# A change to a kernel

A Trainium2 kernel in raw Bass. Each change is traced through the code before it is run; then its result is given, and at the end why.

## The inputs

From the reference program:

~~~python
D_MODEL = 1024
BATCH = 1
SEQ = 512
DEPTH = 2
N_MEM = 256
HEAD_DIM = 64
N_MEM_HEADS = 4
MEM_WIDTH = N_MEM_HEADS * HEAD_DIM
CONV_WIDTH = D_MODEL - MEM_WIDTH
CONV_K = 3
N_Q_HEADS = CONV_WIDTH // HEAD_DIM
N_KV_HEADS = 4
GROUP = N_Q_HEADS // N_KV_HEADS
Q_WIDTH = N_Q_HEADS * HEAD_DIM
KV_WIDTH = N_KV_HEADS * HEAD_DIM
A_PROJ = 3 * CONV_WIDTH + MEM_WIDTH
B_PROJ = Q_WIDTH + MEM_WIDTH
WINDOW = 128
BLOCK = 128
REL_BUCKETS = 32
REL_MAX_DIST = 128
D_FF = ((8 * D_MODEL + 3 * 256 - 1) // (3 * 256)) * 256
N_A = DEPTH // 2
N_B = DEPTH - N_A
EPS = 1e-5
DEPTH_2 = 1
NSA_HEADS = 8
NSA_KV_GROUPS = 2
NSA_HEAD_DIM = 64
NSA_WIDTH = NSA_HEADS * NSA_HEAD_DIM
NSA_KV_WIDTH = NSA_KV_GROUPS * NSA_HEAD_DIM
CMP_LEN = 32
CMP_STRIDE = 16
CMP_HIDDEN = 256
SEL_BLOCK = 64
SEL_TOPN = 16
WINDOW_2 = 512
Q_BLOCK = 128
ROPE_THETA = 500000.0
ROPE_DIM = NSA_HEAD_DIM // 4
RET_HEADS = 4
RET_QK_DIM = 128
RET_V_DIM = 256
RET_QK_WIDTH = RET_HEADS * RET_QK_DIM
RET_CHUNK = 128
def setup_inputs(seed=0):
    out = dict(first_inputs(seed))
    for name, value in second_inputs(seed + 1).items():
        if name != "x":
            out[name + "_2"] = value
    return out
def setup_inputs(seed=0):
    import zlib
    import numpy as np
    out = dict(_drawn_inputs(seed))
    spreads = {}
    factors = {'kv_norm': 4.045,
     'b_sinks': 6.336,
     'mem_norm': 7.334,
     'b_nsa_gate_2': 8.0,
     'cmp_pe_k_2': 64.0,
     'cmp_pe_v_2': 8.0}
    for name, (base, spread) in spreads.items():
        noise = np.random.default_rng([zlib.crc32(name.encode()), seed]).standard_normal(out[name].shape)
        drawn = base * np.exp(spread * noise) if base else spread * noise
        out[name] = __import__('jax').numpy.asarray(drawn.astype(out[name].dtype))
    for name, factor in factors.items():
        out[name] = (out[name] * factor).astype(out[name].dtype)
    return out
~~~

## The kernel

This version passes the check below. Parts that the changes do not touch are left out, as marked.

~~~python
import math
import concourse.bass as bass
import numpy as np
from concourse import mybir
F32 = mybir.dt.float32
R32 = mybir.dt.float32r
BF16 = mybir.dt.bfloat16
ACT = mybir.ActivationFunctionType
ALU = mybir.AluOpType
AX = mybir.AxisListType
P = 128
S = 512
D = 1024
KT = D // P
NMEM = 256
HD = 64
# ... lines 17 to 20 left out
CT = 6
RAW = 4
SLOT = HALF * P
# ... lines 24 to 42 left out
N_Q0 = 100
N_KV1 = 103
# ... lines 45 to 47 left out
N_FFN1 = 124
N_DOWN1 = 168
N_SECOND = 184
N_GATE = 194
N_RET = 195
N_ZN = 211
# ... lines 54 to 56 left out
N_FIN = 255
# ... lines 58 to 61 left out
FIRST_TILES = [6, 7, 0, 1, 2]
LATE_TILES = [3, 4, 5]
NCMP = 31
CLEN = 32
CSTRIDE = 16
GH = 4
# ... lines 68 to 72 left out
def out_index(n):
    return n if n <= N_DOWN0 else n - 8 if n <= N_DOWN1 else n - 16
def build(nc, a, out):
    K1 = 1024
    ROW = 2 * K1
# ... lines 78 to 80 left out
    main = [(base + ROW - 1) // ROW * ROW]
    first_row = main[0]
    g0 = (limit - 2 * FT * ROW) // ROW * ROW
    rest = [g0 + 2 * FT * ROW]
    def at(name, shape, dtype, offset):
        return nc.alloc_sbuf_tensor_at(name, shape, dtype, offset=offset)
    def sb(region, name, shape, dtype=F32):
        size = int(np.prod(shape[1:])) * (2 if dtype == BF16 else 4)
        t = at(name, shape, dtype, region[0])
        region[0] += (size + 31) // 32 * 32
        return t
# ... lines 92 to 94 left out
    raw = sb(main, "raw", [P, RAW, SLOT])
    w_hi = sb(main, "w_hi", [P, 2, SLOT], R32)
    w_lo = sb(main, "w_lo", [P, 2, SLOT], R32)
    tmp_at = main[0]
    tmp = sb(main, "tmp", [P, 4, S])
    rstd = sb(main, "rstd", [P, S])
    diag_at = main[0]
    diag_hi = sb(main, "diag_hi", [P, TB, P], R32)
    acc_at = main[0]
    acc = sb(main, "acc", [P, S])
    mk1_at = main[0]
    mk1 = sb(main, "mk1", [P, 2, NMEM])
    mv1 = sb(main, "mv1", [P, 2, NMEM])
    acc2 = sb(main, "acc2", [P, S])
    ahead = sb(main, "ahead", [P, S], BF16)
    ones_r = sb(main, "ones_r", [P, P], R32)
# ... lines 111 to 117 stand in the diff
    gains = sb(rest, "gains", [P, 8, KT])
    conv_w = sb(rest, "conv_w", [P, CT, 3])
# ... lines 120 to 122 left out
    kc = sb(rest, "kc", [P, 2 * NCMP])
# ... lines 124 to 178 left out
    qn = at("qn", [P, GH, S], F32, g0)
    ks = at("ks", [P, S], F32, g0 + 8 * K1)
    kw = at("kw", [P, S], F32, g0 + 10 * K1)
    windows = [at(f"windows{i}", [P, CLEN // 2, 2 * NCMP], F32, g0 + (12 + 8 * i) * K1) for i in range(2)]
    p_n = at("p_n", [P, 2, GH, S], F32, g0 + 12 * K1)
# ... lines 184 to 190 left out
    oa = at("oa", [P, GH, S], F32, g0 + 40 * K1)
    gate_rows = at("gate_rows", [2 * GW, 24], F32, g0 + 46 * K1)
# ... lines 193 to 199 stand in the diff
    vr = at("vr", [P, TB, RH * RDV], F32, g0 + 72 * K1)
    ya_hi = at("ya_hi", [P, GH, S], R32, g0)
    ya_lo = at("ya_lo", [P, GH, S], R32, g0 + 8 * K1)
# ... lines 203 to 217 left out
    ps = nc.alloc_psum_tensor("ps", [P, 8, S], F32)
    def sem(name):
        return nc.alloc_semaphore(name)
    raw_in = [sem(f"raw_in{i}") for i in range(RAW)]
    x_in = [sem(f"x_in{i}") for i in range(KT)]
    mem_in = sem("mem_in")
# ... lines 224 to 229 stand in the diff
    w_hi_ready = sem("w_hi_ready")
    w_lo_ready = sem("w_lo_ready")
    blk_done = sem("blk_done")
    lin_read = sem("lin_read")
# ... lines 234 to 246 left out
    a_lo_ready = sem("a_lo_ready")
    mem_hi_ready = sem("mem_hi_ready")
    mem_lo_ready = sem("mem_lo_ready")
    conv_step = sem("conv_step")
# ... lines 251 to 264 left out
    ym_lo_ready = sem("ym_lo_ready")
# ... lines 266 to 316 left out
    cmp_gelu = sem("cmp_gelu")
    cmp_turned = sem("cmp_turned")
# ... lines 319 to 324 stand in the diff
    gate_mm = sem("gate_mm")
    gate_ready = sem("gate_ready")
# ... lines 327 to 331 left out
    cm_pT = sem("cm_pT")
# ... lines 333 to 369 left out
        bank, at = SW_PLACE[s][g]
# ... lines 371 to 375 left out
    def late_width(n):
        return len(FIRST_TILES) * P if N_OUT1 <= n < N_OUT2 else len(LATE_TILES) * P if N_OUT2 <= n < N_FFN1 else KT * P
    NS = 16
    NS_FIRST, RT_FIRST = N_RET, N_ZN + 1
# ... lines 380 to 386 left out
    ROPE = {N_SECOND: (0, kcr[:]), **{N_SECOND + 4 + t: (0, qn[:, t, :]) for t in range(GH)},
# ... lines 388 to 394 left out
    ROPES, TURNS = sorted(ROPE), sorted(TURN)
# ... lines 396 to 424 left out
    def bank_of(n):
# ... lines 426 to 431 left out
        if n < N_QM1:
# ... lines 433 to 439 stand in the diff
            def load(n, slot, src, w):
                sp.wait_ge(w_lo_ready, n - (RAW - 1))
                sp.dma_start(raw[:, slot, 0:w], src).then_inc(raw_in[slot], 16)
            mid = KT * P // 2
            sp.dma_start(gains[:], a["gains"]).then_inc(gains_in, 16)
            for n in range(2):
                sp.dma_start(raw[:, n, 0:mid], a["w8"][n][:, 0:mid]).then_inc(first_in[n], 16)
            for k in range(1, KT):
                sp.dma_start(x[:, k, :], a["xT"][:, k, :]).then_inc(x_in[k], 16)
                if k == 3:
                    for n in range(2):
                        sp.dma_start(raw[:, n, mid:KT * P], a["w8"][n][:, mid:KT * P]).then_inc(raw_in[n], 16)
            for n in range(2, RAW):
                sp.dma_start(raw[:, n, 0:KT * P], a["w8"][n]).then_inc(raw_in[n], 16)
# ... lines 454 to 460 left out
            for dst, src in ((w2, "cmp_w2"), (masks, "masks")):
                sp.dma_start(dst[:], a[src]).then_inc(small2_in, 16)
# ... lines 463 to 470 left out
            for n in range(N_QM1, N_OUT1):
                load(n, n % RAW, a["w8"][n - N_QM1 + N_DOWN0], KT * P)
                if n == N_QM1 + 3:
                    sp.wait_ge(lin_read, out_index(N_QM1))
# ... lines 475 to 489 left out
            for n in range(N_SECOND, N_GATE):
                if n == N_SECOND + RAW:
                    sp.wait_ge(lin_read, out_index(N_SECOND))
# ... lines 493 to 503 left out
            with sp.Fori(0, (N_ZR - N_MA) // RAW, 1) as i:
                for j in (0, 2):
                    load(i * RAW + (N_MA + j), (N_MA + j) % RAW, a["w8b"][i * 2 + (B_MA + j // 2)], KT * P)
                    load(i * RAW + (N_MA + j + 1), (N_MA + j + 1) % RAW, a["w_nsa_o"][i * 2 + j // 2], GH * P)
# ... lines 508 to 510 left out
            sp.wait_ge(zl_ready, GH + KT)
# ... lines 512 to 517 left out
            sp.wait_ge(out_done, 16 * 2 * TB)
        @block.gpsimd
# ... lines 520 to 525 stand in the diff
                pool.memset(acc[:], 0.0).then_inc(acc_ready, 1)
                pool.wait_ge(acc_ready, SQUARES * v + 1)
# ... lines 528 to 534 left out
            def power(v, tiles=TB):
                pool.wait_ge(norm_var, v + 1)
                pool.wait_ge(half_ready, 1)
                pool.tensor_tensor(rs[:, 0:tiles], var[:, 0:tiles], half[:, 0:tiles], ALU.pow)\
# ... lines 539 to 570 left out
                pool.wait_ge(acc2_ready, k + 1)
                pool.tensor_tensor(acc2[:], acc2[:], sq2[:, k % 2, :], ALU.add).then_inc(acc2_ready, 1)
# ... lines 573 to 578 stand in the diff
                pool.wait_ge(lin_read, out_index(n) + 1)
                pool.tensor_tensor(dst, strip_of(n), (rope_n, rope_r)[kind][:, 0, :], ALU.mult)\
# ... lines 581 to 595 left out
        def _(act):
            act.dma_start(x[:, 0, :], a["xT"][:, 0, :]).then_inc(x_in[0], 16)
            def split(n, w, slot=None, raw_slot=None, count=None):
                slot = n % 2 if slot is None else slot
                raw_slot = n % RAW if raw_slot is None else raw_slot
                act.wait_ge(raw_in[raw_slot], 16 * (n // RAW + 1) if count is None else count)
                if not isinstance(n, int) or n >= 2:
                    act.wait_ge(blk_done, n - 1)
                act.activation(w_hi[:, slot, 0:w], raw[:, raw_slot, 0:w], ACT.Copy)\
                    .then_inc(w_hi_ready, 1)
            def square(v, k, slot, src, cols=S, first=False):
# ... lines 607 to 611 left out
                act.activation(sq[:, slot, 0:cols], src, ACT.Square).then_inc(sq_ready, 1)
# ... lines 613 to 615 left out
            def spread(v, dst, cols=S):
                act.wait_ge(norm_spread, v + 1)
                act.activation(dst, ps[:, stat_bank, 0:cols], ACT.Copy).then_inc(rstd_ready, 1)
# ... lines 619 to 641 left out
            def mem_evac(layer, t, r):
# ... lines 643 to 646 left out
                act.activation(pT[:, r, 1, :], ps[:, 7, :], ACT.Copy).then_inc(mem_pT1, 1)
            def mem_out(layer, t):
                act.wait_ge(mem_pv, 2 * layer + t + 1)
                dst = ym_hi[:, t, :] if layer else y_hi[:, CT + t, :]
                act.activation(dst, ps[:, mem_out_bank[layer], :], ACT.Copy).then_inc(ym_hi_ready, 1)
            act.wait_ge(ones_ready, 1)
            act.activation(half[:], ones[:, 0:TB], ACT.Copy, scale=-0.5).then_inc(half_ready, 1)
            mid = KT * P // 2
            def first_half(n):
                act.wait_ge(first_in[n], 16)
                act.activation(w_hi[:, n, 0:mid], raw[:, n, 0:mid], ACT.Copy).then_inc(first_hi, 1)
            def second_half(n):
                act.wait_ge(raw_in[n], 16)
                act.activation(w_hi[:, n, mid:KT * P], raw[:, n, mid:KT * P], ACT.Copy).then_inc(w_hi_ready, 1)
# ... lines 661 to 670 left out
            act.wait_ge(raw_in[2], 16)
            act.activation(third_hi[:], raw[:, 2, 0:KT * P], ACT.Copy).then_inc(w_hi_ready, 1)
# ... lines 673 to 682 left out
            def conv_out(i):
                act.wait_ge(conv_step, 5 * i + 5)
                act.activation(y_hi[:, i, :], y_s[:], ACT.Copy).then_inc(yc_hi_ready, 1)
            for n in range(N_QM0, N_OUT0 + 1):
# ... lines 687 to 702 left out
                if n == 4:
                    act.wait_ge(table_mm, 1)
                    act.activation(table[:], ps[0:12, 6, 0:NREL], ACT.Copy, scale=-1.0).then_inc(table_ready, 1)
                    act.wait_ge(small_in, 16 * 4)
                    act.activation(sinks[:], sinks[:], ACT.Copy, scale=-1.0).then_inc(sinks_ready, 1)
                if n == 3:
                    spread(V_MIX0, rstd[:])
                if n in (3, 4, 5):
                    for k in ((0, 1, 2, 3), (4, 5), (6, 7))[n - 3]:
                        square(V_MEM, k, k % 2, memx[:, k, :], NMEM, first=k < 2)
# ... lines 713 to 717 left out
                    mem_out(0, MEM_AT[0][n - MEM_LAG[0]])
            act.wait_ge(table_ready, 1)
# ... lines 720 to 726 stand in the diff
                    for j in range(2):
                        n = i * 4 + (n0 + 2 * j)
# ... lines 729 to 731 left out
                        count = (i + (r0 + 1 + j)) * 16
                        m = i * 2 + j
                        if first and j == 0:
                            split(n + 2, w, 0, 2, count)
                            spread(v, rstd[:])
                            split(n + 3, w, 1, 3, count)
# ... lines 738 to 742 left out
                        act.activation(g_hi[:, m, :], tmp[:, 2 * j + 1, :], ACT.Copy).then_inc(g_hi_ready, 1)
# ... lines 744 to 749 left out
            def down(n0, q0, v, g, r0):
                def body(i, first=False, last=False):
                    for j in range(2):
                        n = i * 4 + (n0 + 2 * j)
                        w = KT * P if last and j else SLOT
                        count = (i + (r0 + 1 + (1 if j else 0))) * 16
# ... lines 756 to 765 left out
            act.wait_ge(lin_read, out_index(N_QM1))
# ... lines 767 to 777 left out
            def sw_evac(u, s):
# ... lines 779 to 781 left out
                tiles = sw_unit(u)[2] // P
                act.activation(pT_sw[s][:, 0:tiles, :], ps[:, 6:6 + tiles, 0:GROUP * P], ACT.Copy)\
                    .then_inc(sw_pT, 1)
            def sw_out(u):
                hp, b, _, _ = sw_unit(u)
                act.wait_ge(sw_pv, u + 1)
                act.activation(y_hi[:, GROUP * hp:GROUP * hp + GROUP, b * P:(b + 1) * P],
                               ps[:, 1, 0:GROUP * P].rearrange("p (g t) -> p g t", g=GROUP),
                               ACT.Copy).then_inc(ys_hi_ready, 1)
# ... lines 791 to 816 left out
            act.wait_ge(lin_read, out_index(N_SECOND))
            act.dma_start(rope_n[:], a["rope"][0]).then_inc(rope_in, 16)
            act.dma_start(rope_r[:], a["rope"][1]).then_inc(rope_in, 16)
            def ns_exps(u):
                keys = ns_unit(u)[3]
                for j in range(GH):
                    act.wait_ge(ns_max, GH * u + j + 1)
# ... lines 824 to 826 left out
            def ns_normalise(u):
                keys = ns_unit(u)[3]
                act.wait_ge(ns_den, 2 * u + 2)
                act.wait_ge(ns_exp, GH * u + GH)
# ... lines 831 to 833 left out
            def ns_evac(u, js):
                b, jp, br, keys = ns_unit(u)
                if u:
                    act.wait_ge(ns_pv, u)
                for j in js:
                    act.wait_ge(ns_turned, GH * u + j + 1)
                    act.activation(pT_n[:, 0:b + 1, j * P:(j + 1) * P],
                                   ps[:, 6 + j % 2, 0:keys].rearrange("p (c t) -> p c t", t=P), ACT.Copy)\
                        .then_inc(ns_pTa, 1)
# ... lines 843 to 849 left out
            def ret_evac(h):
                act.wait_ge(rt_turned, 2 * h + 2)
                act.activation(ob[h // 2][:, h % 2 * 2 + 1, :], ps[:, 7, :], ACT.Copy).then_inc(rt_ob1, 1)
            def gate_split():
                by_tile = w_hi[:, N_GATE % 2, 0:2 * GW * KT].rearrange("p (k h c) -> p k h c", k=KT, h=2)
                act.wait_ge(raw_in[N_GATE % RAW], 16 * (N_GATE // RAW + 1))
                act.wait_ge(blk_done, N_GATE - 1)
                act.activation(by_tile[:, :, 0, :],
                               raw[:, N_GATE % RAW, 0:GW * KT].rearrange("p (k c) -> p k c", k=KT), ACT.Copy)\
                    .then_inc(w_hi_ready, 1)
            def last_split(n):
                act.wait_ge(raw_in[n % RAW], 16 * (n // RAW + 1))
                act.wait_ge(blk_done, N_FIN)
                act.activation(last_hi[:, n % 2], raw[:, n % RAW, 0:KT * P], ACT.Copy).then_inc(w_hi_ready, 1)
            def gate_strip(n, func):
                e = gated_index(n)
                act.wait_ge(lin_read, out_index(n) + 1)
                act.activation(tmp[:, e % 4, :], tmp[:, e % 4, :], func).then_inc(gated, 1)
            def rounded(i, src, dst):
                act.wait_ge(prod_ready, i + 1)
                act.activation(dst, src, ACT.Copy).then_inc(zh_ready, 1)
# ... lines 871 to 889 left out
            for n in range(N_SECOND, N_END):
# ... lines 891 to 911 left out
                if n in (N_SECOND + 4, N_SECOND + 5):
                    for m in on_tensor(n):
                        act.wait_ge(turn_mm, turned_before(m)[1] + 1)
                        act.activation(TURN[m], ps[:, turn_bank(m), :].rearrange("p (b f) -> p b f", b=TB),
                                       ACT.Copy).then_inc(turn_ready, 1)
# ... lines 917 to 934 left out
                if n == RT_FIRST - 1:
                    act.wait_ge(ns_turned, GH * NS)
# ... lines 937 to 939 left out
            act.wait_ge(zl_ready, GH + 2 * KT)
# ... lines 941 to 946 left out
        def _(dve):
            def split(n, w, slot=None, raw_slot=None):
                slot = n % 2 if slot is None else slot
                raw_slot = n % RAW if raw_slot is None else raw_slot
                dve.wait_ge(w_hi_ready, n + 1)
                dve.tensor_tensor(w_lo[:, slot, 0:w], raw[:, raw_slot, 0:w],
                                  w_hi[:, slot, 0:w].bitcast(F32), ALU.subtract).then_inc(w_lo_ready, 1)
            def operand(k, g, count):
                dve.wait_ge(a_hi_ready, count)
                dve.scalar_tensor_tensor(a_lo[:, k, :], x[:, k, :], gains[:, g, bass.ds(k, 1)],
                                         a_hi[:, k, :].bitcast(F32), ALU.mult, ALU.subtract)\
                    .then_inc(a_lo_ready, 1)
# ... lines 959 to 962 left out
            def diagonal(v, tiles=TB, rs=rs):
# ... lines 964 to 966 left out
                dve.tensor_copy(rs_hi[:, 0:tiles], rs[:, 0:tiles]).then_inc(norm_part, 1)
# ... lines 968 to 976 left out
            def scaled(n, bank, dst, factor=None):
                dve.wait_ge(blk_done, n + 1)
# ... lines 979 to 983 left out
            def memory_scaled(n, bank, dst):
                dve.wait_ge(blk_done, n + 1)
                dve.tensor_tensor(dst, ps[:, bank, 0:NMEM], rmem[:], ALU.mult).then_inc(lin_read, 1)
            def residual(k, n, bank):
                dve.wait_ge(blk_done, n + 1)
# ... lines 989 to 1008 left out
            def mem_out(layer, t):
                dve.wait_ge(ym_hi_ready, 2 * layer + t + 1)
                hi, lo = (ym_hi[:, t, :], ym_lo[:, t, :]) if layer else (y_hi[:, CT + t, :], y_lo[:, CT + t, :])
                dve.tensor_tensor(lo, ps[:, mem_out_bank[layer], :], hi.bitcast(F32), ALU.subtract)\
                    .then_inc(ym_lo_ready, 1)
            mid = KT * P // 2
            def first_half(n):
                dve.wait_ge(first_hi, n + 1)
                dve.tensor_tensor(w_lo[:, n, 0:mid], raw[:, n, 0:mid], w_hi[:, n, 0:mid].bitcast(F32),
                                  ALU.subtract).then_inc(first_lo, 1)
            def second_half(n):
                dve.wait_ge(w_hi_ready, n + 1)
                dve.tensor_tensor(w_lo[:, n, mid:KT * P], raw[:, n, mid:KT * P],
                                  w_hi[:, n, mid:KT * P].bitcast(F32), ALU.subtract).then_inc(w_lo_ready, 1)
            def first_square(k):
                dve.wait_ge(sq_ready, k + 1)
                dve.wait_ge(acc_ready, 1 + k)
                dve.tensor_tensor(acc[:], acc[:], sq[:, k % 2, :], ALU.add).then_inc(acc_ready, 1)
            def mem_low(k):
                dve.wait_ge(mem_hi_ready, k + 1)
                dve.scalar_tensor_tensor(mem_lo[:, k, :], memx[:, k, :], gains[:, G_MEM, k:k + 1],
                                         mem_hi[:, k, :].bitcast(F32), ALU.mult, ALU.subtract)\
                    .then_inc(mem_lo_ready, 1)
            for k in range(KT):
# ... lines 1033 to 1036 left out
                if k == 3:
                    second_half(0)
# ... lines 1039 to 1047 stand in the diff
                    .then_inc(yc_lo_ready, 1)
            def convolve_now(n, i):
                dve.wait_ge(lin_read, n + 1)
# ... lines 1051 to 1064 stand in the diff
                if n < N_CONV0:
                    scaled(n, bank, qm0[:, n, :], SCALE)
# ... lines 1067 to 1081 left out
                elif what == 1:
                    scaled(n, bank, v_s[:])
                    convolve_now(n, i)
                    if i:
                        convolve_back(i)
# ... lines 1087 to 1095 left out
                    .then_inc(mv_ready, 1)
            for n in range(N_QM0, N_OUT0 + 1):
# ... lines 1098 to 1104 stand in the diff
                        l0_epilogue(m)
                if n == 9:
# ... lines 1107 to 1112 left out
                if N_CONV < n < N_OUT0:
                    split(n + 1, KT * P)
                if n - MEM_LAG[0] in MEM_AT[0]:
                    mem_evac(0, MEM_AT[0][n - MEM_LAG[0]], 1)
                if n >= 4 and n not in (6, 7, 8):
                    l0_epilogue(n - 1)
# ... lines 1119 to 1124 stand in the diff
                        mem_low(k)
                if n == 2:
# ... lines 1127 to 1234 left out
            def sw_out(u):
                hp, b, _, _ = sw_unit(u)
                dve.wait_ge(ys_hi_ready, u + 1)
                dve.tensor_tensor(y_lo[:, GROUP * hp:GROUP * hp + GROUP, b * P:(b + 1) * P],
                                  ps[:, 1, 0:GROUP * P].rearrange("p (g t) -> p g t", g=GROUP),
                                  y_hi[:, GROUP * hp:GROUP * hp + GROUP, b * P:(b + 1) * P].bitcast(F32),
                                  ALU.subtract).then_inc(ys_lo_ready, 1)
# ... lines 1242 to 1255 left out
            for n in range(N_QM1, N_OUT2 + 1):
# ... lines 1257 to 1280 left out
                if n > N_QM1 and n != N_QM1 + 2 and n not in SW_AT:
                    split(n + 1, late_width(n + 1))
# ... lines 1283 to 1289 left out
                    mem_out(1, MEM_AT[1][n - 2])
                if n - 1 in SW_AT:
# ... lines 1292 to 1302 stand in the diff
            dve.wait_ge(gain_ready, 1)
            down(N_DOWN1, G_PRE, 4 * KT)
            def rotate(n):
                kind, i = ROPE[n][0], turned_before(n)[0]
                dve.wait_ge(rope_in, 16 * 2)
                if kind:
                    dve.wait_ge(lin_read, out_index(n) + 1)
                    first = sum(ROPE[m][0] == 0 for m in ROPES)
                    dve.wait_ge(rope_ready, max(first, i - 1))
                    src, sin, dst = strip_of(n), rope_r[:, 1, :], rot_r[:, i % 2, :]
                    dve.tensor_tensor(dst[0:HD], src[HD:P], sin[HD:P], ALU.mult)
                    dve.tensor_tensor(dst[HD:P], src[0:HD], sin[0:HD], ALU.mult).then_inc(rope_sin, 1)
                    return
                dve.wait_ge(lin_read, out_index(n) + 1)
# ... lines 1317 to 1322 left out
            def gate_split():
                by_tile = w_hi[:, N_GATE % 2, 0:2 * GW * KT].rearrange("p (k h c) -> p k h c", k=KT, h=2)
                dve.wait_ge(w_hi_ready, N_GATE + 1)
                dve.tensor_tensor(by_tile[:, :, 1, :],
                                  raw[:, N_GATE % RAW, 0:GW * KT].rearrange("p (k c) -> p k c", k=KT),
                                  by_tile[:, :, 0, :].bitcast(F32), ALU.subtract).then_inc(w_lo_ready, 1)
# ... lines 1329 to 1332 left out
            def windows_of(i, g, odd):
                if i == 0:
                    dve.wait_ge(rope_ready, 1)
                else:
                    dve.wait_ge(lin_read, out_index(N_SECOND + 1) + 1)
# ... lines 1338 to 1341 left out
                src = bass.AP(tensor=rows.tensor, offset=rows.offset + odd,
# ... lines 1343 to 1380 left out
            def ns_maxima(u):
# ... lines 1382 to 1385 left out
                if u >= 2:
                    dve.wait_ge(ns_turned, GH * (u - 1))
# ... lines 1388 to 1391 left out
            def ns_normalise(u):
                b, jp, br, keys = ns_unit(u)
                dve.wait_ge(ns_exp, GH * u + GH)
# ... lines 1395 to 1405 left out
            def ns_evac(u):
                b, jp, br, keys = ns_unit(u)
                if u:
                    dve.wait_ge(ns_pv, u)
                dve.wait_ge(ns_turned, GH * u + 1)
                dve.tensor_copy(pT_n[:, 0:b + 1, 0:P], ps[:, 6, 0:keys].rearrange("p (c t) -> p c t", t=P))\
                    .then_inc(ns_pTd, 1)
# ... lines 1413 to 1419 stand in the diff
                else:
# ... lines 1421 to 1438 left out
            def ret_norm(h):
# ... lines 1440 to 1442 left out
                for ic in range(TB):
                    dve.tensor_scalar(on[:, ic, :], ret_bank(ic), bn2[:, h % 2, ic, 0:1],
                                      bn2[:, h % 2, ic, 1:2], ALU.subtract, ALU.mult).then_inc(rt_norm, 1)
# ... lines 1446 to 1448 left out
            def left_over(i, src, hi, lo):
                dve.wait_ge(zh_ready, i + 1)
                dve.tensor_tensor(lo, src, hi.bitcast(F32), ALU.subtract).then_inc(zl_ready, 1)
            def epilogue(n):
# ... lines 1453 to 1457 left out
                elif n == N_GATE:
                    dve.wait_ge(blk_done, n + 1)
# ... lines 1460 to 1484 left out
                elif n < N_ZR:
# ... lines 1486 to 1488 left out
                    else:
                        dve.wait_ge(blk_done, n + 1)
                        dve.wait_ge(gated, e + 1)
                        dve.tensor_tensor(merged[:, i, :], t, ps[:, bank, :], ALU.mult).then_inc(lin_read, 1)
                elif n < N_FIN:
# ... lines 1494 to 1496 left out
                    else:
                        dve.wait_ge(blk_done, n + 1)
# ... lines 1499 to 1503 left out
            for n in range(N_SECOND, N_END):
                if n == N_SECOND + 3:
# ... lines 1506 to 1514 stand in the diff
                if RT_FIRST + 1 <= n < RT_FIRST + 1 + RH:
                    ret_statistics(n - RT_FIRST - 1)
                if NS_FIRST < n < NS_FIRST + NS:
                    ns_maxima(n - NS_FIRST)
                if n == NS_FIRST + 1:
# ... lines 1520 to 1522 left out
                elif N_SECOND < n < N_END - 3 and n != N_MA + 1:
                    split(n + 1, width(n + 1))
                if N_END - 3 <= n < N_END - 1:
                    m = n + 1
                    dve.wait_ge(w_hi_ready, m + 1)
                    dve.tensor_tensor(last_lo[:, m % 2], raw[:, m % RAW, 0:KT * P],
                                      last_hi[:, m % 2].bitcast(F32), ALU.subtract).then_inc(w_lo_ready, 1)
# ... lines 1530 to 1570 left out
                if n == N_SECOND + 9:
                    dve.wait_ge(cmp_turned, 1)
                    dve.tensor_copy(hid[:].rearrange("p i m c -> p (i m c)"), ps[:, 7, 0:8 * NCMP])\
                        .then_inc(cmp_hid, 1)
                if n == N_GATE:
                    dve.wait_ge(cmp_mm, 1)
                    dve.wait_ge(kc_clear, 1)
                    for g in range(2):
# ... lines 1579 to 1585 stand in the diff
                if NS_FIRST < n < NS_FIRST + NS:
                    ns_normalise(n - NS_FIRST)
# ... lines 1588 to 1613 left out
                post_add(b)
        @block.tensor
# ... lines 1616 to 1624 stand in the diff
                    order = [k for k in order if k not in late[2]] + late[2]
# ... lines 1626 to 1631 stand in the diff
                    wh, wl = wh[:, k * rows:(k + 1) * rows], wl[:, k * rows:(k + 1) * rows]
                    a_h, a_l = tiles[k] if tiles else (hi[:, k0 + k, 0:cols], lo[:, k0 + k, 0:cols])
                    pe.matmul(o, wh, a_h, start=start and at == 0, stop=False)
                    pe.matmul(o, wh, a_l, start=False, stop=False)
                    ins = pe.matmul(o, wl, a_h, start=False, stop=stop and at == kt - 1)
                    if at == kt - 1:
                        ins.then_inc(blk_done, 1)
                    if aside:
                        aside(at)
            def first_strips():
                for k in range(KT):
                    for n in range(2):
                        hi_in, lo_in = (first_hi, first_lo) if k < KT // 2 else (w_hi_ready, w_lo_ready)
# ... lines 1645 to 1649 left out
                        if k == 0 or n:
                            pe.wait_ge(a_lo_ready, k + 1)
# ... lines 1652 to 1654 left out
                        else:
                            pe.wait_ge(lo_in, n + 1)
                            pe.matmul(o, wl, a_hi[:, k, :], start=False, stop=False)
                            pe.wait_ge(a_lo_ready, k + 1)
                            ins = pe.matmul(o, wh, a_lo[:, k, :], start=False, stop=k == KT - 1)
                        if k == KT - 1:
                            ins.then_inc(blk_done, 1)
# ... lines 1662 to 1675 left out
            def mem_scores_of(layer, t):
# ... lines 1677 to 1679 left out
                if layer == 0 and t:
                    pe.wait_ge(ym_lo_ready, 1)
                if layer:
                    pe.wait_ge(lin_read, out_index(N_QM1 + 1) + 1)
# ... lines 1684 to 1701 left out
            def mem_values(layer, t):
                w, pT, mv = 2 * layer + t, (pmT0, pmT1)[layer], (mv0, mv1)[layer]
                pe.wait_ge(mem_pT0, 2 * w + 2)
# ... lines 1705 to 1710 stand in the diff
                                        mv[:, c, t * P + HD * r:t * P + HD * r + HD], pT[:, r, c, :],
                                        start=(c == 0), stop=(c == 1))
                ins.then_inc(mem_pv, 1)
            def mem_beside(layer, n, at):
                if at == 0 and n in MEM_AT[layer]:
                    mem_scores_of(layer, MEM_AT[layer][n])
                late = 2 * (n == N_KV1)
                if at == 1 + late and n - MEM_LAG[layer] in MEM_AT[layer]:
                    mem_turn(layer, MEM_AT[layer][n - MEM_LAG[layer]], 1)
# ... lines 1720 to 1728 stand in the diff
                if n > N_CONV:
                    mem_beside(0, n, at)
# ... lines 1731 to 1734 left out
            for n in range(N_CONV0, N_OUT0):
# ... lines 1736 to 1765 left out
                else:
                    strip(n, a_hi, a_lo, bank_of(n), third=n == N_CONV0,
                          aside=lambda at, n=n: begin_beside(n, at))
            def out_phase(n0, late):
                for m in range(KT):
                    n = n0 + m
                    pe.wait_ge(lin_read, out_index(n) - 1)
                    strip(n, y_hi, y_lo, out_bank(n), late=None if m else late)
            def out_late(n0):
                for m in range(KT):
                    n = n0 + m
                    pe.wait_ge(lin_read, out_index(n) - 1)
                    strip(n, y_hi, y_lo, out_bank(n), kt=len(LATE_TILES),
                          tiles=[(y_hi[:, k, :], y_lo[:, k, :]) for k in LATE_TILES])
            def ffn(n0, v, q0, count):
                def body(i, first=False):
                    for j in range(4):
                        n = i * 4 + (n0 + j)
                        if first and j == 1:
                            sums(v)
                        if first and j == 2:
                            spread(v)
# ... lines 1788 to 1794 stand in the diff
            def down(layer, n0, q0):
                with pe.Fori(0, KT // 2, 1) as i:
                    for j in range(2):
                        n = i * 4 + (n0 + 2 * j)
                        pe.wait_ge(lin_read, i * 2 + (q0 + j - 1))
                        pe.wait_ge(g_lo_ready, FT * layer + HALF)
                        strip(n, g_hi, g_lo, j, kt=HALF, slot=0, stop=False)
                        pe.wait_ge(g_lo_ready, FT * (layer + 1))
                        strip(n + 1, g_hi, g_lo, j, kt=HALF, k0=HALF, slot=1, start=False)
            pe.wait_ge(yc_lo_ready, CT - 1)
            pe.wait_ge(ym_lo_ready, 2)
            out_phase(N_OUT0, (yc_lo_ready, CT, [CT - 1]))
            ffn(N_FFN0, V_FFN0, out_index(N_FFN0), KT)
            down(0, N_DOWN0, out_index(N_DOWN0))
            def sw_scores_of(u):
# ... lines 1810 to 1814 left out
                pe.wait_ge(lin_read, out_index(N_Q1 + GROUP - 1 if hp else N_Q0 + GROUP - 1) + 1)
# ... lines 1816 to 1839 left out
            def sw_values(u):
# ... lines 1841 to 1845 left out
                else:
                    pe.wait_ge(ym_lo_ready, 4)
# ... lines 1848 to 1869 left out
            for n in range(N_QM1, N_OUT2):
                if n == N_QM1 + 1:
                    sums(V_MIX1)
                if n in (N_Q0 + 2, N_OUT1):
                    if n == N_OUT1:
                        pe.wait_ge(lin_read, out_index(N_KV1 + 1) + 1)
                        pe.wait_ge(sw_pT, NSW)
                    else:
                        pe.wait_ge(lin_read, out_index(N_KV0 + 1) + 1)
                        pe.wait_ge(mem_pT1, 6)
# ... lines 1880 to 1885 stand in the diff
                    if n - 2 == N_QM1 + 5:
                        pe.wait_ge(vn_ready, 1)
# ... lines 1888 to 1893 left out
                if last:
                    pe.wait_ge(lin_read, out_index(last[-1]) + 1)
                if n == N_KV1:
                    pe.wait_ge(mem_exp, 32)
                beside = lambda at, n=n: l1_beside(n, at, KT)
                if n >= N_OUT1:
                    if n == N_OUT1:
                        pe.wait_ge(ym_lo_ready, 4)
                    kt = len(FIRST_TILES)
                    strip(n, y_hi, y_lo, bank_of(n), kt=kt,
                          tiles=[(y_hi[:, k, :], y_lo[:, k, :]) if k < CT else (ym_hi[:, k - CT, :], ym_lo[:, k - CT, :])
                                 for k in FIRST_TILES],
                          late=(ys_lo_ready, TB, [2, 3, 4]) if n == N_OUT1 else None,
                          aside=lambda at, n=n: l1_beside(n, at, kt - 1))
# ... lines 1908 to 1915 left out
            def turn(n):
                pe.wait_ge(lin_read, out_index(n) + 1)
# ... lines 1918 to 1957 left out
            def cmp_scores(h):
                bank = (1, 7)[h]
                if h == 0:
                    pe.wait_ge(cmp_ready, 3)
                    pe.wait_ge(lin_read, out_index(N_SECOND + 9) + 1)
# ... lines 1963 to 1973 left out
            def ns_scores_of(u):
                b, jp, br, keys = ns_unit(u)
                if u:
                    pe.wait_ge(ns_max, GH * u)
# ... lines 1978 to 2001 left out
            def ns_values(u):
# ... lines 2003 to 2013 left out
                if br:
                    pe.wait_ge(cm_pT, u // 2 + 1)
# ... lines 2016 to 2054 left out
            def gates_of(n):
                slot, bank = n % 2, bank_of(n)
                pe.wait_ge(w_lo_ready, n + 1)
# ... lines 2058 to 2071 left out
            def final_tile(i, b, h):
                slot = (N_FIN + i) % 2
# ... lines 2074 to 2132 left out
            for n in range(N_SECOND, N_END):
# ... lines 2134 to 2209 left out
                else:
                    strip(n, a_hi, a_lo, bank_of(n), ready=(a_lo_ready, 4 * KT) if n == N_SECOND else None,
                          aside=beside_gates if n == NS_FIRST else beside_cmp if n == N_SECOND + 8 else
# ... lines 2213 to 2220 left out
def relative_onehot():
    exact, count, far = 16, 32, 128
# ... lines 2223 to 2331 left out
~~~

## The check

Each version is built for the chip and then run in the instruction-level simulator with its race detector on. The run must end, and the outputs must be finite and agree with the reference within bounds. A version can fail by a data race, a semaphore race, a deadlock, NaN or inf, wrong values, a read of memory that it has not written, or a refusal by the build. The simulator fills memory that was never written with NaN and refuses most reads of bytes that still belong to an earlier tile.

## Change 1, to the kernel above

~~~diff
--- before.py
+++ after.py
@@ -111,7 +111,7 @@
     w2 = sb(main, "w2", [P, 2, 2, HD])
     ident = sb(main, "ident", [P, P])
     masks = sb(main, "masks", [P, P + TB * NCMP], BF16)
-    vc = sb(main, "vc", [NCMP, 2, HD])
+    vc = sb(main, "vc", [P, 2, HD])
     ones = sb(lead, "ones", [P, P])
     gate_n = sb(lead, "gate_n", [P, TB, 24])
     hid = sb(lead, "hid", [P, 2, 2, 2 * NCMP])
@@ -193,7 +193,7 @@
     gate_b = at("gate_b", [1, 24 * TB], F32, g0 + 47 * K1)
     hidT = at("hidT", [2 * NCMP, 2, 256], F32, g0 + 16 * K1)
     p_c = at("p_c", [P, 2, GH * 2, 2, NCMP], F32, g0 + 48 * K1)
-    pT_c = at("pT_c", [NCMP, GH * P], F32, g0 + 52 * K1)
+    pT_c = at("pT_c", [P, GH * P], F32, g0 + 52 * K1)
     w1 = at("w1", [P, 2, CLEN // 2, 256], F32, g0 + 56 * K1)
     qr = at("qr", [P, RH, S], F32, g0 + 56 * K1)
     kr = at("kr", [P, RH, S], F32, g0 + 64 * K1)
@@ -224,6 +224,8 @@
     gains_in = sem("gains_in")
     const_in = sem("const_in")
     first_in = [sem(f"first_in{i}") for i in range(2)]
+    half_hi = sem("half_hi")
+    half_lo = sem("half_lo")
     first_hi = sem("first_hi")
     first_lo = sem("first_lo")
     small_in = sem("small_in")
@@ -319,6 +321,8 @@
     cmp_hid = sem("cmp_hid")
     cmp_mm = sem("cmp_mm")
     kc_clear = sem("kc_clear")
+    vc_clear = sem("vc_clear")
+    pT_c_clear = sem("pT_c_clear")
     cmp_ready = sem("cmp_ready")
     x1_ready = sem("x1_ready")
     gate_in = sem("gate_in")
@@ -433,7 +437,7 @@
             return n % 2
         if n < N_QM1 + 4:
             return (0, 1, 6, 1)[n - N_QM1]
-        return 5 if n >= N_KV1 and n % 2 else 0
+        return 1 if n == N_Q0 + 2 else 5 if n >= N_KV1 and n % 2 else 0
     with nc.Block() as block:
         @block.sync
         def _(sp):
@@ -520,6 +524,7 @@
         def _(pool):
             pool.memset(ones[:], 1.0).then_inc(ones_ready, 1)
             pool.memset(kc[:], 0.0).then_inc(kc_clear, 1)
+            pool.memset(vc[:], 0.0).then_inc(vc_clear, 1)
             def clear(v):
                 if v:
                     pool.wait_ge(norm_spread, v)
@@ -573,6 +578,8 @@
             power(V_LAST)
             pool.wait_ge(norm_var, V_PRE + 1)
             pool.tensor_tensor(rs2[:], var[:], half[:], ALU.pow).then_inc(norm_pow, 1)
+            pool.wait_ge(lin_read, out_index(N_SECOND))
+            pool.memset(pT_c[:], 0.0).then_inc(pT_c_clear, 1)
             for i, n in enumerate(m for t in range(N_SECOND, N_END) for m in handled(t) if m in ROPE):
                 kind, dst = ROPE[n]
                 pool.wait_ge(rope_in, 16 * 2)
@@ -720,7 +727,15 @@
             act.dma_start(scratch, table[:].unsqueeze(1).to_broadcast([12, COPIES, NREL])).then_inc(table_out, 16)
             def out_phase(n0, v, g):
                 for n in range(n0 + 1, n0 + KT + 1):
-                    split(n + 1, late_width(n + 1))
+                    if n + 1 == N_FFN1:
+                        act.wait_ge(raw_in[N_FFN1 % RAW], 16 * (N_FFN1 // RAW + 1))
+                        act.wait_ge(blk_done, N_FFN1 - 1)
+                        act.activation(w_hi[:, N_FFN1 % 2, 0:mid], raw[:, N_FFN1 % RAW, 0:mid], ACT.Copy)\
+                            .then_inc(half_hi, 1)
+                        act.activation(w_hi[:, N_FFN1 % 2, mid:KT * P], raw[:, N_FFN1 % RAW, mid:KT * P], ACT.Copy)\
+                            .then_inc(w_hi_ready, 1)
+                    else:
+                        split(n + 1, late_width(n + 1))
                     residual(n - 1 - n0, out_index(n - 1), v, g, (n - 1 - n0) % 2, first=n - 1 - n0 < 2)
             def ffn(layer, n0, v, q0, r0):
                 def body(i, first=False, last=False):
@@ -1039,9 +1054,11 @@
                     second_half(1)
             dve.wait_ge(w_hi_ready, 3)
             dve.tensor_tensor(third_lo[:], raw[:, 2, 0:KT * P], third_hi[:].bitcast(F32), ALU.subtract)                .then_inc(w_lo_ready, 1)
-            for k in range(KT):
+            for k in range(KT - 2):
                 first_square(k)
             split(3, KT * P)
+            for k in range(KT - 2, KT):
+                first_square(k)
             def conv_low(i):
                 dve.wait_ge(yc_hi_ready, i + 1)
                 dve.tensor_tensor(y_lo[:, i, :], y_s[:], y_hi[:, i, :].bitcast(F32), ALU.subtract)\
@@ -1051,14 +1068,15 @@
                 dve.tensor_tensor(v_s[:], v_s[:], u_s[:], ALU.mult).then_inc(conv_step, 1)
                 dve.wait_ge(conv_step, 5 * i + 1)
                 dve.tensor_scalar(y_s[:], v_s[:], conv_w[:, i, 2:3], None, ALU.mult).then_inc(conv_step, 1)
-            def convolve_back(i):
-                for back in (1, 2):
+            def convolve_back(i, taps=(1, 2)):
+                for back in taps:
                     dve.wait_ge(conv_step, 5 * i + 1 + back)
                     dve.scalar_tensor_tensor(y_s[:, back:S], v_s[:, 0:S - back],
                                              conv_w[:, i, 2 - back:3 - back], y_s[:, back:S],
                                              ALU.mult, ALU.add).then_inc(conv_step, 1)
             def convolve_gate(n, i):
                 dve.wait_ge(lin_read, n + 1)
+                dve.wait_ge(conv_step, 5 * i + 4)
                 dve.tensor_tensor(y_s[:], y_s[:], u_s[:], ALU.mult).then_inc(conv_step, 1)
             def l0_epilogue(n):
                 bank = bank_of(n)
@@ -1098,7 +1116,7 @@
                 if n in (3, 4, 5, 9):
                     split(n + 1, KT * P)
                 if n == 5:
-                    convolve_back(0)
+                    convolve_back(0, (1,))
                 if n == 3:
                     dve.wait_ge(rstd_ready, 1)
                     for m in range(3):
@@ -1119,6 +1137,7 @@
                 if (6 <= n <= N_CONV and n != 9) or n == N_OUT0:
                     split(n + 1, KT * P)
                 if n == 6:
+                    convolve_back(0, (2,))
                     convolve_gate(N_CONV0 + 2, 0)
                 if n == 1:
                     for k in range(KT // 2):
@@ -1292,11 +1311,19 @@
                     sw_out(SW_AT[n - 1])
             for m in range(KT):
                 residual(m, N_OUT2 + m, out_bank(N_OUT2 + m))
-                if m < KT - 1:
+                if m < KT - 2:
                     split(N_OUT2 + m + 2, late_width(N_OUT2 + m + 2))
-                if m > 2:
+                if 2 < m < KT - 2:
                     operand(m - 3, G_FFN1, 3 * KT + m - 2)
-            for k in range(KT - 3, KT):
+                if m == KT - 2:
+                    slot, src = N_FFN1 % 2, N_FFN1 % RAW
+                    dve.wait_ge(half_hi, 1)
+                    dve.tensor_tensor(w_lo[:, slot, 0:mid], raw[:, src, 0:mid], w_hi[:, slot, 0:mid].bitcast(F32),
+                                      ALU.subtract).then_inc(half_lo, 1)
+                    dve.wait_ge(w_hi_ready, N_FFN1 + 1)
+                    dve.tensor_tensor(w_lo[:, slot, mid:KT * P], raw[:, src, mid:KT * P],
+                                      w_hi[:, slot, mid:KT * P].bitcast(F32), ALU.subtract).then_inc(w_lo_ready, 1)
+            for k in range(KT - 5, KT):
                 operand(k, G_FFN1, 3 * KT + k + 1)
             split(N_FFN1 + 1, late_width(N_FFN1 + 1))
             ffn(1, N_FFN1, V_FFN1, out_index(N_FFN1))
@@ -1413,7 +1440,8 @@
             def cmp_evac(u):
                 if ns_unit(u)[2]:
                     dve.wait_ge(cm_turned, u // 2 + 1)
-                    dve.tensor_copy(pT_c[:], ps[0:NCMP, 6, :]).then_inc(cm_pT, 1)
+                    dve.wait_ge(pT_c_clear, 1)
+                    dve.tensor_copy(pT_c[0:NCMP, :], ps[0:NCMP, 6, :]).then_inc(cm_pT, 1)
             def ret_mask(h):
                 if h == 0:
                     dve.wait_ge(decay_in, 16)
@@ -1506,9 +1534,11 @@
                     dve.wait_ge(rstd_ready, V_LAST + 1)
                     epilogue(N_SECOND)
                     epilogue(N_SECOND + 1)
+                if n == NS_FIRST + 1:
+                    ns_evac(0)
                 if n >= N_SECOND + 3:
                     epilogue(n - 1)
-                if NS_FIRST < n <= NS_FIRST + NS:
+                if NS_FIRST + 1 < n <= NS_FIRST + NS:
                     ns_evac(n - 1 - NS_FIRST)
                 if n == N_MA + 1:
                     split(n + 1, width(n + 1))
@@ -1579,7 +1609,8 @@
                         rows = slice(HD * g, HD * g + HD)
                         dve.tensor_copy(kc[rows, g * NCMP:(g + 1) * NCMP], ps[rows, 4, 256:256 + NCMP])\
                             .then_inc(cmp_ready, 1)
-                    dve.tensor_copy(vc[:], ps[0:NCMP, 7, 256:256 + P].rearrange("p (g d) -> p g d", g=2))\
+                    dve.wait_ge(vc_clear, 1)
+                    dve.tensor_copy(vc[0:NCMP], ps[0:NCMP, 7, 256:256 + P].rearrange("p (g d) -> p g d", g=2))\
                         .then_inc(cmp_ready, 1)
                 if n == NS_FIRST + 1:
                     cmp_normalise()
@@ -1616,9 +1647,9 @@
         def _(pe):
             def strip(n, hi, lo, bank, kt=KT, k0=0, cols=S, slot=None, start=True, stop=True,
                       ready=None, rows=P, late=None,
-                      aside=None, tiles=None, third=False):
+                      aside=None, tiles=None, third=False, halves=False):
                 slot = n % 2 if slot is None else slot
-                pe.wait_ge(w_lo_ready, n + 1)
+                pe.wait_ge(half_lo, 1) if halves else pe.wait_ge(w_lo_ready, n + 1)
                 o = ps[0:rows, bank, 0:cols]
                 order = list(range(kt))
                 if late:
@@ -1626,6 +1657,8 @@
                 for at, k in enumerate(order):
                     if late and k == late[2][0]:
                         pe.wait_ge(late[0], late[1])
+                    if halves and k == kt // 2:
+                        pe.wait_ge(w_lo_ready, n + 1)
                     if ready:
                         pe.wait_ge(ready[0], ready[1] + k + 1)
                     wh, wl = (third_hi, third_lo) if third else (w_hi[:, slot], w_lo[:, slot])
@@ -1705,6 +1738,7 @@
                 pe.wait_ge(mem_pT1, 2 * w + 2)
                 if layer and t:
                     pe.wait_ge(ym_lo_ready, 3)
+                    pe.wait_ge(lin_read, out_index(N_Q0 + 2) + 1)
                 for c in range(2):
                     for r in range(2):
                         ins = pe.matmul(ps[HD * r:HD * r + HD, mem_out_bank[layer], :],
@@ -1720,9 +1754,9 @@
                 if at == 5 + late // 2 and n - MEM_LAG[layer] in MEM_AT[layer]:
                     mem_values(layer, MEM_AT[layer][n - MEM_LAG[layer]])
             def begin_beside(n, at):
-                if n == 3 and at == 0:
+                if n == 3 and at == 1:
                     sums(V_MIX0)
-                if n == 3 and at == 6:
+                if n == 3 and at == 7:
                     spread(V_MIX0)
                 if n == 9 and at == 3:
                     spread(V_MEM, 2)
@@ -1788,7 +1822,8 @@
                         if not first:
                             pe.wait_ge(lin_read, i * 4 + (q0 + j - 3))
                         strip(n, a_hi, a_lo, j, slot=j % 2,
-                              ready=(a_lo_ready, count) if first and j == 0 else None)
+                              ready=(a_lo_ready, count) if first and j == 0 else None,
+                              halves=first and j == 0 and n0 == N_FFN1)
                 body(0, first=True)
                 with pe.Fori(1, FT // 2, 1) as i:
                     body(i)
@@ -1880,6 +1915,8 @@
                     for b in range(TB):
                         ins = pe.transpose(ps[:, 7, b * P:(b + 1) * P], vT[:, b * P:(b + 1) * P], ident[:])
                     ins.then_inc(v_turned, 1)
+                if n == N_Q0 + 2:
+                    pe.wait_ge(ym_lo_ready, 3)
                 if n - 2 in MEM_AT[1]:
                     pe.wait_ge(lin_read, out_index(N_QM1 + 3) + 1)
                     pe.wait_ge(rstd_ready, V_MIX1 + 1)
~~~

### Trace

1. Hunks in order.
 - `vc` and `pT_c` grow from NCMP (31) to 128 partitions, with the same bytes per partition.
 - Semaphores added: `half_hi`, `half_lo`, `vc_clear`, `pT_c_clear`.
 - `bank_of(N_Q0 + 2)` goes from bank 0 to bank 1.
 - Pool clears `vc` early, and `pT_c` after `lin_read` reaches `out_index(N_SECOND)`.
 - ACT `out_phase` splits strip N_FFN1 in two halves.
 - DVE does squares 0..5, `split(3)`, then squares 6 and 7.
 - `convolve_back` gets `taps`, and `convolve_gate` gets a wait.
 - Tap 1 of tile 0 stays at n == 5; tap 2 moves to n == 6.
 - The DVE residual loop before FFN1 is reordered with half splits.
 - `cmp_evac` and the `vc` copy write rows 0:NCMP after the clears.
 - `ns_evac(0)` moves ahead of `epilogue(195)`.
 - PE: `strip` gains `halves`; two waits are added around bank 1; `sums` and `spread` in strip 3 move one place later.

2. Space. `sb` counts `shape[1:]`, so `vc` stays 2*64*4 = 512 bytes per partition. `pT_c` stays 2048 bytes at g0+52K. `p_c` ends at 48K + 2*4*2*2*31*4 = 48K + 3968, below 52K, and `w1` starts at 56K. Lines 184 to 190 and 203 to 217 are left out, so other tenants are not visible.

3. The clear of `pT_c` covers bytes that held FFN operands (2*22 rows of 2 KiB from g0). Can PE still read them? `out_index(184)` = 168. DVE raises `lin_read` to 168 only after the last down block, whose `blk_done` it awaited. PE's reads are therefore over, and Pool's wait closes this. `lin_read` reaches 168 without Pool's later work, so no cycle shows.

4. Is every row written before PE reads it? `cmp_evac` waits `pT_c_clear` 1 and then increments `cm_pT`, on which PE waits. The `vc` copy waits `vc_clear` and then increments `cmp_ready`, on which `cmp_scores` waits for 3. If PE now contracts 128 rows, rows 31..127 are zero on both sides. The copies have 31 partitions from partition 0 on both sides, and Pool touches only SBUF. Both operands are legal.

5. Bank 1 at strip 102. From the constants, FFN1 124 - 16 = 108 = N_OUT1. N_FFN1 + 44 = 168 agrees with N_DOWN1. Strip 102 follows Q strips 100 and 101, and N_KV1 = 103. Earlier tenants of bank 1 are strips 97 and 99 and apparently the layer 1 memory output; later `sw_out` reads it. Strip 102 now waits `ym_lo_ready` 3: two from layer 0 plus layer 1 t = 0. DVE's `mem_out` follows ACT's through `ym_hi_ready`, so both readers are done. Strip 99's reader is covered because `pe.wait_ge(lin_read, out_index(N_KV0 + 1) + 1)` already stands before 102, as N_KV0 + 1 is 99.

6. Does the wait for 3 precede the PE work that produces it? Before 102, PE already waits `mem_pT1` 6, which is 2w+2 for w = 2, layer 1 t = 0. So its turn is issued at or before strip 101, and `mem_values` runs at place 5 of that same strip. The producer comes first.

7. `mem_values(1, 1)` waits for `lin_read` of 102. The `late = 2 * (n == N_KV1)` case places it in strip 103, at place 6. Strip 102 is finished by then, and `epilogue(102)` needs only `blk_done` 103. A cycle would need DVE to wait, ahead of `epilogue(102)`, for something that PE issues from there on, as `mem_out(1, 1)` does. Lines 1283 to 1289 are left out, so that order is not printed; nothing printed shows a cycle. `sw_values` waits `ym_lo_ready` 4, hence comes after both readers of bank 1.

8. FFN1 halves on ACT. In `out_phase(116)`, n = 123 gives n + 1 = 124. It waits for `raw_in[0]` at 16*32 and `blk_done` 123, so strip 122, the last user of slot 0, is done. One `w_hi_ready` increment keeps the count. n = 124 calls `split(125)` normally. Layer 0 never reaches 124.

9. DVE side. m = 0..5 splits 118..123; m = 6 does 124 in halves; m = 7 splits nothing. Operands: m = 3, 4, 5 do k = 0, 1, 2, and the tail does 3..7. All eight run once, with counts 3*KT+1..3*KT+8. `residual(7)` needs strip 123, whose weights were split at m = 5. No cycle.

10. PE side. Strip 124 waits `half_lo` 1, reads columns below 512 for k = 0..3, and at k == 4 waits `w_lo_ready` 125. In `body(0, first=True)`, j = 0 gives slot 0 = 124 % 2. Is bank protection weaker? Both the old and the new first wait come after `residual(6)` on DVE. SP's reload of raw slot 0 waits for the second increment; VectorE is strict FIFO by the Trainium skill's TensorE page, and that later subtract completes after the first. The Trainium skill's VectorE page warns about same-engine read-after-write without a semaphore; the halves touch disjoint columns, so none arises.

11. Squares. With only two `sq` slots, can ACT stall before `split(3)`? Square 7 needs slot 1 after square 5, and square 6 needs slot 0 after square 4. Both are consumed before DVE's `split(3)`: `acc_ready` is 1 + 6 = 7. ACT can finish all eight even if its own split of 3 comes after them. Strip 3 starts on `w_lo_ready` 4, and `sums` at place 1 needs only squares 6 and 7, which wait on nothing from strip 3. `spread` at place 7 still precedes strip 4, and DVE's `rstd_ready` wait at n == 3 needs nothing from strip 4.

12. Convolution tile 0. Steps 1 and 2 come in `convolve_now` at n == 4. Tap 1 waits 2 and gives 3; at n == 5 `l0_epilogue(4)` handles the gate strip. Could that destroy `v_s`, which tap 2 reads at n == 6? The gate multiply uses `u_s`, and `v_s` is rewritten by `what == 1`, next strip 14, whose epilogue comes only after n == 6. Tap 2 waits 3 and gives 4; the gate waits 4 and gives 5. For i > 0 the gate wait is 5i+4, met by the two taps in `convolve_back(i)`.

13. `ns_evac(0)` at n == 196 waits `ns_turned` 1 before `epilogue(195)`. If PE needed 195's `lin_read` before turning unit 0, this would hang. The visible output waits in `out_phase` and `out_late` have the form `out_index(n) - 1`, meaning the epilogue of n - 2. The schedule lines 2134 to 2209 are left out. The data wait itself is kept, so bank 6 is read only after the transpose.

14. Weighing. No printed line shows a race, an uncovered read or a wrong count. The riskiest new access is strip 102 writing bank 1, closed by `pe.wait_ge(ym_lo_ready, 3)` before it and by `lin_read` of 102 before `mem_values(1, 1)`. The residual risk is a hang in the unprinted DVE or PE order of steps 7 and 13. The forecast is a pass.

Verdict before the run: it passes the check (chance of passing: 80 in 100).

### Result

The version passed the check. It also gave the right result on a Trainium2 chip.

## Why change 1 passed

A near version failed with a data race:

~~~text
RaceCondition: Single-core race (core 0)
READ(y_s_102) without proper synchronization with prior op WRITE(y_s_102) which is DVE instruction #48, but this READ is only synchronized with DVE instructions through #46.
[cut]
~~~

From that version to this one:

~~~diff
--- before.py
+++ after.py
@@ -1077,4 +1077,5 @@
             def convolve_gate(n, i):
                 dve.wait_ge(lin_read, n + 1)
+                dve.wait_ge(conv_step, 5 * i + 4)
                 dve.tensor_tensor(y_s[:], y_s[:], u_s[:], ALU.mult).then_inc(conv_step, 1)
             def l0_epilogue(n):
~~~

It holds because tap 2 of tile 0 is complete before the gate multiply reads `y_s`. The change moves that tap from n == 5 to n == 6, directly before `convolve_gate(N_CONV0 + 2, 0)`.

Previously `convolve_back(0)` preceded `l0_epilogue(4)` at n == 5. `dve.wait_ge(lin_read, n + 1)` in the gate, met likely by that epilogue, therefore covered both taps as well. Now `convolve_back(0, (2,))` comes after the epilogue, and the `lin_read` wait no longer reaches it. `dve.wait_ge(conv_step, 5 * i + 4)` replaces the lost cover: tap 1 gives 3, tap 2 gives 4, the gate waits for 4 and gives 5.

The near version lacks only this wait. Its message reports a read of `y_s` ordered with DVE only through #46 while the write is #48. That pair is likely the gate and tap 2, since the message does not name the reader's line.

The deciding rule is that program order on DVE does not make a read-after-write safe. The message applies it, and the Trainium skill's VectorE page measures stale same-engine reads on trn2 where no semaphore stands between two consecutive operations. The near version was checked only in the simulator; its chip run is not run.

The trace in hindsight. The forecast was right. Step 12 decides: it counts tap 1 to 3, tap 2 to 4 and the gate's wait at 4, which recounts correctly. It tests only `v_s` as the endangered buffer, though, and never says that the moved tap falls outside the gate's `lin_read` wait on `y_s`. Step 14 then names bank 1 as the riskiest access, while the near failure lies in the convolution.

Steps 7 and 13 rested on left-out DVE and PE lines, and step 2 left other tenants open. The pass settles the doubts about a hang in 7 and 13, in the simulator and on the chip that was run.

To carry over. When a DVE instruction is moved later past the increment that a following reader waits for, check that the reader still has a wait covering the moved write. Here a wait on the step count of the last tap is needed, even between neighbours on one engine.
